# A change to a kernel

A Trainium2 kernel in raw Bass. Each change is traced through the code before it is run; then its result is given, and at the end why.

## The inputs

From the reference program:

~~~python
D_MODEL = 1024
BATCH = 1
SEQ = 1024
DEPTH = 1
DEC_BATCH = 8
DEC_SEQ = 1
PAST_LEN = 8192
PAGE_SIZE = 128
N_META = 16
RMS_EPS = 1e-6
MLA_HEADS = 16
Q_LORA = 384
KV_LORA = 256
NOPE_DIM = 64
ROPE_DIM = 32
V_DIM = D_MODEL // MLA_HEADS
ROPE_THETA = 10000.0
Q_BLOCK = 128
MLA_SCALE = (NOPE_DIM + ROPE_DIM) ** -0.5
NEG_BIG = -1e30
GDN_HEADS = 8
GDN_DK = 128
GDN_DV = D_MODEL // GDN_HEADS
GDN_KEY = GDN_HEADS * GDN_DK
GDN_VAL = GDN_HEADS * GDN_DV
GDN_QKV = 2 * GDN_KEY + GDN_VAL
CONV_W = 4
CHUNK = 64
N_GROUPS = 4
EXPERTS_PER_GROUP = 8
N_EXPERTS = N_GROUPS * EXPERTS_PER_GROUP
TOP_K = 2
D_EXPERT = 256
MOE_BLOCK = 128
OFF_KV = Q_LORA
OFF_QKV = OFF_KV + KV_LORA + ROPE_DIM
OFF_Z = OFF_QKV + GDN_QKV
OFF_B = OFF_Z + GDN_VAL
OFF_A = OFF_B + GDN_HEADS
OFF_GM = OFF_A + GDN_HEADS
OFF_GG = OFF_GM + D_MODEL
D_IN = OFF_GG + D_MODEL
IN_SPLITS = [OFF_KV, OFF_QKV, OFF_Z, OFF_B, OFF_A, OFF_GM, OFF_GG]
kernel_name = 'hybrid_mla_gdn_hmoe_step'
~~~

The reference program's inputs, by name, type and shape:

~~~text
x_prompt: float32 [1, 1024, 1024]
x_sample: float32 [8, 1, 1024]
cache_kv_latent: float32 [1, 640, 128, 256]
cache_k_rope: float32 [1, 640, 128, 32]
page_table: int32 [8, 64]
state_conv: float32 [1, 8, 3, 3072]
state_gdn: float32 [1, 8, 8, 128, 128]
meta_tokens: float32 [16, 1024]
norm_mix: float32 [1, 1024]
w_in: float32 [1, 1024, 6832]
q_norm: float32 [1, 384]
w_uq: float32 [1, 384, 16, 96]
kv_norm: float32 [1, 256]
w_uk: float32 [1, 256, 16, 64]
w_uv: float32 [1, 256, 16, 64]
conv_w: float32 [1, 4, 3072]
a_log: float32 [1, 8]
dt_bias: float32 [1, 8]
gdn_norm: float32 [1, 128]
w_out: float32 [1, 1024, 1024]
norm_ffn: float32 [1, 1024]
w_group: float32 [1, 1024, 4]
b_group: float32 [1, 4]
w_router: float32 [1, 1024, 32]
b_router: float32 [1, 32]
w_gate: float32 [1, 32, 1024, 256]
w_up: float32 [1, 32, 1024, 256]
w_down: float32 [1, 32, 256, 1024]
norm_final: float32 [1024]
~~~

## The kernel

This version passes the check below. Parts that the changes do not touch are left out, as marked.

~~~python
from contextlib import ExitStack
import concourse.bass as bass
from concourse import mybir
F32 = mybir.dt.float32
I32 = mybir.dt.int32
F32R = mybir.dt.float32r
BF16 = mybir.dt.bfloat16
ALU = mybir.AluOpType
ACT = mybir.ActivationFunctionType
AX_X = mybir.AxisListType.X
AX_XY = mybir.AxisListType.XY
P = 128
D = 1024
KD = D // P
NS = 8
# ... lines 16 to 18 left out
ROWS = NS + PROMPT
# ... lines 20 to 25 left out
QL = 384
KQ = QL // P
CL = 256
NOPE = 64
ROPE = 32
HALF = ROPE // 2
QK = NOPE + ROPE
CK = CL + ROPE
MLA_SCALE = QK ** -0.5
# ... lines 35 to 38 left out
PAGE_SETS = PAGES * PAGE // (P * PAGE_ROWS)
GH = 8
DK = 128
GC = 3 * GH
# ... lines 43 to 45 left out
GROUPS = 4
# ... lines 47 to 49 left out
BLOCKS = (2 * ROWS + EXPERTS * (P - 1) + P - 1) // P
# ... lines 51 to 54 left out
BANK = 512
# ... lines 56 to 70 left out
    def sb(self, name, shape, dt=F32):
        return self.stack.enter_context(self.nc.sbuf_tensor(name, shape, dt))
    def ps(self, name, shape):
        return self.stack.enter_context(self.nc.psum_tensor(name, shape, F32))
    def sem(self, name):
        self.sems.append(self.nc.alloc_semaphore(name=name))
        return self.sems[-1]
# ... lines 78 to 85 left out
    def link(ins):
        count[0] += 1
        ins.then_inc(sem, 1)
        eng.wait_ge(sem, count[0])
# ... lines 90 to 94 left out
        last = nc.tensor.matmul(out, lhs[a], rhs[b], start=(start and i == 0), stop=(stop and i == 2))
# ... lines 96 to 98 left out
    k.ident = k.sb("ident", [P, P])
# ... lines 100 to 106 left out
        turned = s.ps("vec_ps", [P, P])
# ... lines 108 to 131 left out
def project_input(k):
# ... lines 133 to 137 left out
    W = G3 * P
# ... lines 139 to 163 left out
    with k.scope() as s:
# ... lines 165 to 171 left out
        lat = s.sb("pi_lat", [P, 3, QL])
# ... lines 173 to 195 left out
        bias, rate = (s.sb(f"gg_{n}", [P, GH]) for n in ("bias", "rate"))
        gv, gneg, ge, gl = (s.sb(f"gg_{n}", [P, NB, GH]) for n in ("v", "neg_abs", "exp", "ln"))
        gtotal = s.sb("gg_total", [P, NT, GH])
        acc = s.ps("pi_acc", [P, 6, BANK])
        extra = s.ps("pi_extra", [P, 2, BANK])
        turned = extra[:].rearrange("p b (c t) -> p (b c) t", t=P)
# ... lines 202 to 209 left out
        acc_ready, acc_kept = s.sem("pi_acc_ready"), s.sem("pi_acc_kept")
        lat_out = [s.sem(f"pi_lat_out{i}") for i in range(3)]
        state_loaded, state_turned, state_kept = (s.sem(f"pi_state_{n}") for n in ("loaded", "turned", "kept"))
        zero_made, zeroed = s.sem("pi_zero_made"), s.sem("pi_zeroed")
        tap, conv_done, silu_done, sq_done, summed, logged, norm_ready, normed = (s.sem(f"pi_{n}") for n in (
            "tap", "conv_done", "silu_done", "sq_done", "summed", "logged", "norm_ready", "normed"))
# ... lines 216 to 223 left out
        with nc.Block() as block:
# ... lines 225 to 343 left out
                def turn(t):
                    n = TILES[t][1]
                    pe.wait_ge(scaled, t + 1)
                    if t:
                        pe.wait_ge(kept, t)
                    for c in range(KD):
                        last = nc.tensor.transpose(turned[:, c, 0:n], xn[0:n, t % 2, c * P:(c + 1) * P], k.ident[0:n, 0:n])
                    last.then_inc(turn_done, 1)
# ... lines 352 to 423 left out
            def _(dve):
                def split_weights(job, pieces=range(4)):
# ... lines 426 to 428 left out
                    for i in pieces:
                        mine = piece[:, i % 2, :, 0:n]
# ... lines 431 to 467 left out
                for b in range(2):
                    half = slice(b * (GC // 2), (b + 1) * (GC // 2))
# ... lines 470 to 564 left out
            def _(act):
# ... lines 566 to 588 left out
                def scale(t):
# ... lines 590 to 626 left out
                def inverse_root(j):
                    mine = nr[:, j % NR, :]
# ... lines 629 to 632 left out
                for u in range(ALLG):
# ... lines 634 to 640 left out
                    for b, (a0, a1) in enumerate(SPANS):
                        ps = acc[:, 3 * (u % 2) + b, 0:a1 - a0]
# ... lines 643 to 682 left out
def gdn_prompt(k):
    nc, d = k.nc, k.dram
    H2 = GH // 2
    Q = P // 2
# ... lines 687 to 689 left out
    with k.scope() as s:
# ... lines 691 to 701 left out
        M = s.sb("gp_M", [P, 2, H2, Q])
# ... lines 703 to 718 left out
        prods, taken, turned, owned, updated, faded, added = (s.sem(f"gs_{n}") for n in (
# ... lines 720 to 725 left out
        ks_done, vn_done, upd_done, out_done, summed = (s.sem(f"gp_{n}") for n in ("ks_done", "vn_done", "upd_done", "out_done", "summed"))
# ... lines 727 to 749 left out
        with nc.Block() as block:
# ... lines 751 to 985 left out
            def _(dve):
# ... lines 987 to 992 left out
                def scale(c):
# ... lines 994 to 1015 left out
                for b in range(-1, NT):
# ... lines 1017 to 1031 left out
                    def keep_out():
                        mine = zg[:, b % 2, 0, :, 0:nb]
# ... lines 1034 to 1098 left out
                    for l in range(1, LV[f]):
# ... lines 1100 to 1102 left out
                        for hv in range(2):
                            mine = xy[0:n, f % 2, hv, :, :, 0:w]
# ... lines 1105 to 1135 left out
            def _(pool):
                def mask(c):
                    n = size(c)
                    pool.wait_ge(decay_exp, c + 1)
                    mine = decay[0:n, :, 0:n]
# ... lines 1141 to 1145 left out
                for b in range(-1, NT):
# ... lines 1147 to 1161 left out
                    def gates():
                        mine = zg[:, b % 2, 0, :, 0:nb]
                        pool.wait_ge(zg_loaded[b % 2], 32 * (b // 2 + 1))
                        nc.gpsimd.tensor_tensor(mine, mine, zg[:, b % 2, 1, :, 0:nb], ALU.mult).then_inc(zg_made, 1)
                    def mix():
                        mine = zg[:, b % 2, 0, :, 0:nb]
# ... lines 1168 to 1198 left out
                    if f:
                        level(5)
                        pool.wait_ge(owned, f)
                        mine = Sh[:, (f - 1) % 2]
# ... lines 1203 to 1275 left out
def attend_prompt(k):
    nc, d = k.nc, k.dram
    PAIRS = HEADS // 2
    PER = 2 * NT
    U = PAIRS * PER
    W = PAIRS * NT
    STEPS = 7
# ... lines 1283 to 1287 left out
    with k.scope() as s:
# ... lines 1289 to 1292 left out
        gm, mix = s.sb("at_gm", [P, 2, ROWS]), s.sb("at_mix", [P, 2, ROWS])
        p = s.sb("at_p", [P, 3, PROMPT])
        pT = s.sb("at_pT", [P, 2, 2, NT, P])
        og = s.sb("at_og", [P, 2, P])
        tc, ts = (s.sb(f"at_{n}", [QK, BANK]) for n in ("tc", "ts"))
        mx, nm, l, il = (s.sb(f"at_{n}", [P, 2]) for n in ("mx", "nm", "l", "il"))
        sc = s.ps("at_sc", [P, 5, BANK])
# ... lines 1300 to 1310 left out
        place, gap = s.sb("at_place", [P, 2]), s.sb("at_gap", [P, PAGE_SETS, NS])
        placed, rows_made = s.sem("at_placed"), s.sem("at_rows_made")
        loaded, eyes, swapped = (s.sem(f"at_{n}") for n in ("loaded", "eyes", "swapped"))
# ... lines 1314 to 1316 left out
        scored, maxed, negated, expd, inverted, normed = (s.sem(f"at_{n}") for n in ("scored", "maxed", "negated", "expd", "inverted", "normed"))
        p_turned, pT_kept, valued, gated, mixed = (s.sem(f"at_{n}") for n in ("p_turned", "pT_kept", "valued", "gated", "mixed"))
# ... lines 1319 to 1347 left out
        with nc.Block() as block:
# ... lines 1349 to 1377 left out
            def _(pool):
# ... lines 1379 to 1402 left out
                def mix_in(w):
# ... lines 1404 to 1408 left out
                    mine = mix[:, hp % 2, r0:r0 + n]
# ... lines 1410 to 1420 left out
            def _(pe):
                def make(hp, step):
# ... lines 1423 to 1430 left out
                    if step < 4:
                        a, half = divmod(step, 2)
# ... lines 1433 to 1472 left out
                def turn(u, late):
                    n = shape(u)[3]
                    pe.wait_ge(normed, u + 1)
                    for g in range(first[u], first[u + 1]):
                        if (g - first[u] == 2) != late:
                            continue
                        if g >= 2:
                            pe.wait_ge(pT_kept, g - 1)
                        for j in range(groups[g][1], groups[g][2]):
                            k0, kn = keys(j)
                            last = nc.tensor.transpose(tp[0:kn, g % 2, j - groups[g][1], 0:n], p[0:n, u % 3, k0:k0 + kn], k.ident[0:n, 0:n])
                        last.then_inc(p_turned, 1)
# ... lines 1485 to 1534 left out
                for u in range(U + 3):
# ... lines 1536 to 1539 left out
                    if u < U:
                        hp, t, a = shape(u)[0:3]
                        if t == 0 and a == 0:
                            wait_kept(pe, hp, STEPS - 1)
# ... lines 1544 to 1555 left out
                    if u < U and has_middle(u):
                        pe.wait_ge(expd, u)
                        if hp + 1 < PAIRS:
                            wait_kept(pe, hp + 1, STEPS - 1)
                        scores(u, True).then_inc(scored, 1)
            @block.vector
            def _(dve):
                def take(hp, step):
# ... lines 1564 to 1567 left out
                    dve.wait_ge(mid_made, STEPS * hp + step + 1)
                    nc.vector.tensor_copy(keyT[0:NOPE, 2 * (hp % 2) + 1, c0 - NS:c1 - NS], mid[NOPE:P, :]).then_inc(mid_kept_v, 1)
                def softmax_max(u):
# ... lines 1571 to 1573 left out
                    nc.vector.reduce_max(mx[0:n, i:i + 1], scf[0:n, base:base + kl], AX_X).then_inc(maxed, 1)
                    dve.wait_ge(maxed, u + 1)
                    nc.vector.tensor_scalar(nm[0:n, i:i + 1], mx[0:n, i:i + 1], -MLA_SCALE, None, ALU.mult).then_inc(negated, 1)
                def normalise(u):
# ... lines 1578 to 1580 left out
                    nc.vector.reciprocal(il[0:n, i:i + 1], l[0:n, i:i + 1]).then_inc(inverted, 1)
                    dve.wait_ge(inverted, u + 1)
                    nc.vector.tensor_scalar(p[0:n, u % 3, 0:kl], p[0:n, u % 3, 0:kl], il[0:n, i:i + 1], None, ALU.mult).then_inc(normed, 1)
                def gate(w):
# ... lines 1585 to 1591 left out
                    nc.vector.tensor_tensor(og[:, w % 2, 0:n], op[:, 0:n], gm[:, hp % 2, r0:r0 + n], ALU.mult).then_inc(gated, 1)
                def page_rows(x):
# ... lines 1594 to 1596 left out
                    elif x == 1:
                        dve.wait_ge(rows_made, 1)
                        for i in range(4):
                            rows = slice(32 * i, 32 * i + 32)
                            last = nc.vector.tensor_tensor(gap[rows], table_f[rows, 2 * i + 1], table_f[rows, 2 * i], ALU.subtract)
                        last.then_inc(rows_made, 1)
                    elif x == 2:
                        dve.wait_ge(rows_made, 2)
                        for i in range(4):
                            rows = slice(32 * i, 32 * i + 32)
                            last = nc.vector.scalar_tensor_tensor(out=gap[rows], in0=gap[rows], scalar=place[rows, 0:1], in1=table_f[rows, 2 * i], op0=ALU.mult, op1=ALU.add)
                        last.then_inc(rows_made, 1)
                    else:
                        dve.wait_ge(rows_made, 3)
                        nc.vector.tensor_scalar(k.rows_of[:], gap[:], float(PAGE // PAGE_ROWS), place[:, 1:2], ALU.mult, ALU.add)
                def keep_latents(t):
# ... lines 1613 to 1615 left out
                    nc.vector.tensor_copy(k.latT[:, :, r0:r0 + n], tp[:, 0, 0:2, 0:n])
                    for i in range(4):
                        nc.vector.tensor_copy(keyT[NOPE:QK, i, c0 - NS:r0 + n - NS], tp[NOPE:QK, 0, 2, c0 - r0:n])
                    nc.vector.tensor_tensor(k.qlT[:, :, r0:r0 + n], tp[:, 1, 0:KQ, 0:n],
                                            k.vecT[:, V_Q:V_GDN].unsqueeze(2).to_broadcast([P, KQ, n]), ALU.mult).then_inc(lat_kept, 1)
                for t in range(AHEAD):
                    keep_latents(t)
                dve.wait_ge(loaded, 16)
                nc.vector.tensor_copy(future[:], future32[:])
                nc.vector.tensor_copy(eye[:], k.ident[:]).then_inc(eyes, 1)
                for j in range(NT):
# ... lines 1627 to 1630 left out
                    nc.vector.tensor_copy(val[0:n, j, 0:BANK], sc[0:n, 3 * (j % 2), :]).then_inc(v_kept_v, 1)
                    if j >= LATER:
                        take(0, j - LATER)
                for step in range(NT - LATER, STEPS):
# ... lines 1635 to 1647 left out
            def _(act):
                def take(hp, step):
                    mid = mid_of(hp, step)
                    act.wait_ge(mid_made, STEPS * hp + step + 1)
                    slot = 2 * (hp % 2)
                    if step < 4:
                        c0, c1 = HALVES[step % 2]
                        nc.scalar.copy(qT[:, slot + step // 2, c0:c1], mid).then_inc(mid_kept_a, 1)
                    elif step < 6:
                        c0, c1 = HALVES[step - 4]
                        nc.scalar.copy(keyT[0:NOPE, slot, c0 - NS:c1 - NS], mid[0:NOPE, :]).then_inc(mid_kept_a, 1)
                    else:
                        q = mid[:, 0:2 * HEAD_ROWS].rearrange("p (a r) -> p a r", a=2)
                        for a in range(2):
                            nc.scalar.copy(k.q0N[a * NOPE:(a + 1) * NOPE, hp, :], q[0:NOPE, a, 0:NS])
                        for a in range(2):
                            nc.scalar.copy(keyT[0:NOPE, slot + a, 0:META], mid[a * NOPE:(a + 1) * NOPE, 2 * HEAD_ROWS:2 * HEAD_ROWS + META])
                        nc.scalar.copy(qT[:, slot:slot + 2, 0:HEAD_ROWS], q).then_inc(mid_kept_a, 1)
                def keep_turned(u):
                    n = shape(u)[3]
                    w, a = divmod(u, 2)
                    for g in range(first[u], first[u + 1]):
                        x0, x1 = groups[g][1:]
                        act.wait_ge(p_turned, g + 1)
                        if w >= 2 and g == first[u]:
                            act.wait_ge(valued, w - 1)
                        if x0 == 0:
                            last = nc.scalar.copy(pT[0:META, w % 2, a, 0, 0:n], tp[0:META, g % 2, 0, 0:n])
                        lo = max(x0, 1)
                        if x1 > lo:
                            last = nc.scalar.copy(pT[:, w % 2, a, lo:x1, 0:n], tp[:, g % 2, lo - x0:x1 - x0, 0:n])
                        last.then_inc(pT_kept, 1)
                for j in range(2):
                    n = CHUNKS[j][1]
                    act.wait_ge(v_made, j + 1)
                    nc.scalar.copy(val[0:n, j, BANK:], sc[0:n, 3 * (j % 2) + 1, :]).then_inc(v_kept_a, 1)
                act.wait_ge(wq_loaded, 16 * KQ)
                w = k.wuq[:].rearrange("p c h n -> p (c h) n")
                nc.scalar.copy(w[:, :, QK:QK + HALF], w[:, :, NOPE + HALF:QK])
                nc.scalar.copy(w[:, :, QK + HALF:P], w[:, :, NOPE:NOPE + HALF]).then_inc(swapped, 1)
                for j in range(2, NT):
                    n = CHUNKS[j][1]
                    act.wait_ge(v_made, j + 1)
                    nc.scalar.copy(val[0:n, j, BANK:], sc[0:n, 3 * (j % 2) + 1, :]).then_inc(v_kept_a, 1)
                    if j >= LATER:
                        take(0, j - LATER)
                for step in range(NT - LATER, STEPS):
                    take(0, step)
                for u in range(U + 2):
                    if u >= 2:
                        keep_turned(u - 2)
                    if u < U:
                        hp, t, a, n, kl, base = shape(u)
                        i = u % 2
                        act.wait_ge(negated, u + 1)
                        if u >= 3:
                            act.wait_ge(p_turned, first[u - 2])
                        nc.scalar.activation(p[0:n, u % 3, 0:kl], scf[0:n, base:base + kl], ACT.Exp, bias=nm[0:n, i:i + 1], scale=MLA_SCALE,
                                             accum_out=l[0:n, i:i + 1]).then_inc(expd, 1)
                        if step_of(u):
                            take(*step_of(u))
def attend_sample(k):
# ... lines 1710 to 1787 stand in the diff
                    if u >= 2:
                        pe.wait_ge(wukT_kept, u - 1)
                    for x in range(4):
                        j, c = 2 * u + x // 2, x % 2
                        last = nc.tensor.transpose(tw[:, u % 2, x * P:(x + 1) * P], k.wuk[:, c, j * P:(j + 1) * P], k.ident[:])
                    last.then_inc(wukT_made, 1)
                nc.tensor.transpose(sc[:, 1, 0:NS], k.new_row[:, 0:P], k.ident[0:NS, 0:NS])
                nc.tensor.transpose(sc[:, 1, NS:2 * NS], k.new_row[:, P:2 * P], k.ident[0:NS, 0:NS])
                nc.tensor.transpose(sc[0:ROPE, 1, 2 * NS:3 * NS], k.new_row[:, CL:CK], k.ident[0:NS, 0:NS]).then_inc(q_made, 1)
                pe.wait_ge(wukT_kept, 4)
                for c in range(2):
                    for h in range(HEADS):
                        j, a = divmod(h, 2)
                        into = ppf if a else vp
                        last = nc.tensor.matmul(into[:, c * KD * NS + j:(c + 1) * KD * NS:KD], wukT[a * NOPE:(a + 1) * NOPE, j, c * P:(c + 1) * P],
# ... lines 1803 to 1823 stand in the diff
                        else:
# ... lines 1825 to 1838 stand in the diff
                    pe.wait_ge(expd, t + 1)
# ... lines 1840 to 1855 stand in the diff
                for t in range(STEPS):
                    score(t, 0)
# ... lines 1858 to 1875 stand in the diff
                nc.vector.memset(q4[:], 0.0).then_inc(q_cleared, 1)
                nc.vector.memset(qrb[:], 0.0).then_inc(q_cleared, 1)
# ... lines 1878 to 1884 stand in the diff
                dve.wait_ge(q_made, 1)
                nc.vector.tensor_copy(newT[:], sc[:, 1, 0:2 * NS].rearrange("p (c x) -> p c x", c=2))
# ... lines 1887 to 1947 stand in the diff
                def keep_p(t):
# ... lines 1949 to 1956 stand in the diff
                spread(nc.scalar.copy, (2, 3)).then_inc(q_spread_a, 1)
# ... lines 1958 to 1969 stand in the diff
        rows = k.dram[name][0].rearrange("e (p c) n -> e p (c n)", p=P)
        sp.dma_start(to[:, i, :], rows[bass.ds(e, 1)].rearrange("e p n -> p (e n)")).then_inc(k.w_loaded[i], 16)
def load_down(k, sp, b, i):
    e = sp.value_load(k.block_expert[0:1, b:b + 1], min_val=0, max_val=EXPERTS - 1)
    rows = k.dram["w_down"][0].rearrange("e (p c) n -> e p (c n)", p=P)
    sp.dma_start(k.wd[:, i, :], rows[bass.ds(e, 1)].rearrange("e p n -> p (e n)")).then_inc(k.d_loaded[i], 16)
def project_output(k):
    nc, d = k.nc, k.dram
    NL = GROUPS + EXPERTS
    with k.scope() as s:
        w = s.sb("po_w", [P, KD, D])
        mix = s.sb("po_mix", [P, KD, ROWS])
        wr = s.sb("po_wr", [P, KD, NL])
        br = s.sb("po_br", [P, NL])
        nf = s.sb("po_nf", [P, D])
        x, h = k.resid, s.sb("po_h", [P, 2, D])
        square = s.sb("po_square", [P, D])
        hT = s.sb("po_hT", [P, 2, KD, P])
        ss, mean, inv, rstd = (s.sb(f"po_{n}", [P, NT]) for n in ("ss", "mean", "inv", "rstd"))
        before = s.sb("ro_before", [P, P])
        iota, lane = s.sb("ro_iota", [P, 64]), s.sb("ro_lane", [P, 1])
# ... lines 1991 to 1997 left out
        le, se, M, pos = (s.sb(f"ro_{n}", [P, EXPERTS]) for n in ("le", "se", "m", "pos"))
# ... lines 1999 to 2011 left out
        acc = s.ps("po_acc", [P, 2, 2, BANK])
        turned = s.ps("po_turned", [P, KD, P])
        lps = s.ps("po_lps", [P, BANK])
        rank_ps = s.ps("ro_rank", [P, BANK])
        MIX_PARTS = [(0, 2), (2, 5), (5, NT)]
        loaded, w_loaded, mix_loaded = s.sem("po_loaded"), [[s.sem(f"po_w_loaded{b}{i}") for i in range(4)] for b in range(2)], [s.sem(f"po_mix_loaded{i}") for i in range(3)]
        x_loaded, rows_loaded, route_loaded = s.sem("po_x_loaded"), s.sem("po_rows_loaded"), s.sem("ro_loaded")
        stored = [s.sem(f"po_stored{i}") for i in range(2)]
        made, added, squared, meaned, inverted, rooted, normed, turn_done, hT_kept, routed, logits_kept = (
            s.sem(f"po_{n}") for n in ("made", "added", "squared", "meaned", "inverted", "rooted", "normed", "turned",
# ... lines 2022 to 2028 left out
        with nc.Block() as block:
            @block.sync
            def _(sp):
                def load_w(b, i):
                    cols = slice(b * BANK, (b + 1) * BANK)
                    sp.dma_start(w[:, 2 * i:2 * i + 2, cols], d["w_out"][0][2 * i * P:(2 * i + 2) * P, cols].rearrange("(c p) n -> p c n", p=P)).then_inc(w_loaded[b][i], 16)
                def load_mix(i):
                    a, e = MIX_PARTS[i]
                    rows = slice(TILES[a][0], TILES[e - 1][0] + TILES[e - 1][1])
# ... lines 2038 to 2046 left out
                sp.dma_start(nf[:], d["norm_ffn"][0].partition_broadcast(P)).then_inc(loaded, 16)
                sp.dma_start(wr[:, :, 0:GROUPS], d["w_group"][0].rearrange("(c p) n -> p c n", p=P)).then_inc(loaded, 16)
                sp.dma_start(wr[:, :, GROUPS:NL], d["w_router"][0].rearrange("(c p) n -> p c n", p=P)).then_inc(loaded, 16)
                sp.dma_start(br[:, 0:GROUPS], d["b_group"][0].partition_broadcast(P)).then_inc(loaded, 16)
                sp.dma_start(br[:, GROUPS:NL], d["b_router"][0].partition_broadcast(P)).then_inc(loaded, 16)
# ... lines 2052 to 2065 left out
            def _(pool):
                def scatter(t):
# ... lines 2068 to 2072 left out
                    for i in range(2):
                        nc.gpsimd.indirect_dma_start(
                            out=d["slot_token"], out_offset=bass.IndirectOffsetOnAxis(ap=sparse_i[0:n, t, i:i + 1], axis=0),
                            in_=token[0:n, t:t + 1], in_offset=None).then_inc(scattered, 16)
# ... lines 2077 to 2081 left out
                for t, (r0, n) in enumerate(TILES):
                    pool.wait_ge(normed, t + 1)
                    pool.dma_start(d["ffn_in"][r0:r0 + n, :], h[0:n, t % 2, :]).then_inc(stored[t % 2], 16)
# ... lines 2085 to 2090 left out
                nc.gpsimd.indirect_dma_start(out=slots[:], out_offset=None, in_=d["slot_token"].rearrange("(r p) o -> r (p o)", p=P),
                                             in_offset=bass.IndirectOffsetOnAxis(ap=row_i[0:BLOCKS, 0:1], axis=0)).then_inc(slots_loaded, 16)
                pool.wait_ge(stored[0], 16 * 5)
                pool.wait_ge(stored[1], 16 * 4)
# ... lines 2095 to 2097 left out
                nc.gpsimd.indirect_dma_start(out=k.x[0][:], out_offset=None, in_=d["ffn_in"],
                                             in_offset=bass.IndirectOffsetOnAxis(ap=k.idx[0][:, 0:1], axis=0),
# ... lines 2100 to 2102 left out
            def _(pe):
                def turn(t):
                    n = TILES[t][1]
                    pe.wait_ge(normed, t + 1)
                    if t:
                        pe.wait_ge(hT_kept, t)
                    for c in range(KD):
                        last = nc.tensor.transpose(turned[:, c, 0:n], h[0:n, t % 2, c * P:(c + 1) * P], k.ident[0:n, 0:n])
                    last.then_inc(turn_done, 1)
                def route(t):
                    n = TILES[t][1]
                    pe.wait_ge(hT_kept, t + 1)
                    if t == 0:
                        pe.wait_ge(loaded, 16 * 5)
# ... lines 2117 to 2152 left out
                nc.tensor.matmul(lps[0:1, 0:BLOCKS], bef[0:BLOCKS, :], k.ident[0:BLOCKS, 0:BLOCKS], start=True, stop=True).then_inc(found_turned, 1)
                pe.wait_ge(slots_kept, 1)
                nc.tensor.transpose(rank_ps[:, 2 * EXPERTS:2 * EXPERTS + BLOCKS], slots_f[:], k.ident[0:BLOCKS, 0:BLOCKS]).then_inc(slots_turned, 1)
            @block.vector
            def _(dve):
                V = nc.vector
                link = chained(dve, step)
                def first_of(out, x, top, width, n):
                    mine = s4 if width == GROUPS else se
# ... lines 2162 to 2167 left out
                def select(t):
# ... lines 2169 to 2182 left out
                    V.tensor_tensor(M[0:n], a, b, ALU.add).then_inc(counted, 1)
                def place(t):
# ... lines 2185 to 2284 left out
def experts(k):
# ... lines 2286 to 2290 left out
    with k.scope() as s:
# ... lines 2292 to 2301 left out
        stored = [s.sem(f"ex_stored{i}") for i in range(2)]
# ... lines 2303 to 2321 left out
        with nc.Block() as block:
# ... lines 2323 to 2345 left out
            def _(pool):
                def gather(b, i):
# ... lines 2348 to 2353 left out
                    nc.gpsimd.indirect_dma_start(out=x[i][:], out_offset=None, in_=d["ffn_in"],
                                                 in_offset=bass.IndirectOffsetOnAxis(ap=idx[i][:, 0:1], axis=0),
# ... lines 2356 to 2361 left out
            def _(pe):
                def turn(b, i):
                    pe.wait_ge(gathered[i], (b - i) * 8 + 16)
                    if not fixed(b) or b >= 1:
                        pe.wait_ge(x_kept_a, b)
                        pe.wait_ge(x_kept_v, b)
                    for c in range(KD):
                        last = nc.tensor.transpose(xps[:, c // 4, c % 4, :], x[i][:, c:D:KD], k.ident[:])
                    last.then_inc(x_turned, 1)
# ... lines 2371 to 2428 left out
def combine(k):
    nc, d = k.nc, k.dram
    with k.scope() as s:
# ... lines 2432 to 2437 left out
        gathered, stored = ([s.sem(f"co_{n}{i}") for i in range(3)] for n in ("gathered", "stored"))
        half, added, squared, meaned, inverted, rooted, normed = (s.sem(f"co_{n}") for n in (
            "half", "added", "squared", "meaned", "inverted", "rooted", "normed"))
        with nc.Block() as block:
# ... lines 2442 to 2453 left out
            def _(pool):
                for t, (r0, n) in enumerate(TILES):
                    if t >= 3:
                        pool.wait_ge(added, t - 2)
                    for j in range(2):
                        nc.gpsimd.indirect_dma_start(out=y[j][t % 3][0:n, :], out_offset=None, in_=d["expert_out"],
                                                     in_offset=bass.IndirectOffsetOnAxis(ap=k.dest[0:n, j, t:t + 1], axis=0)).then_inc(gathered[t % 3], 16)
            @block.vector
            def _(dve):
# ... lines 2463 to 2468 left out
                def scale(t):
# ... lines 2470 to 2506 left out
        k.q0T = k.sb("q0T", [QK, HEADS, NS])
# ... lines 2508 to 2516 left out
            k.wuv = both.sb("wuv", [P, 2, D])
# ... lines 2518 to 2523 left out
                k.latT = s.sb("latT", [P, 2, ROWS])
# ... lines 2525 to 2604 left out
~~~

## The check

Each version is built for the chip and then run in the instruction-level simulator with its race detector on. The run must end, and the outputs must be finite and agree with the reference within bounds. A version can fail by a data race, a semaphore race, a deadlock, NaN or inf, wrong values, a read of memory that it has not written, or a refusal by the build. The simulator fills memory that was never written with NaN and refuses most reads of bytes that still belong to an earlier tile.

## Change 1, to the kernel above

~~~diff
--- before.py
+++ after.py
@@ -1710,78 +1710,84 @@
     nc, d = k.nc, k.dram
     R, G = PAGE_ROWS, PAGE_SETS
     STEPS = 2 * G
+    SLOT = 10
     W = HEADS
     Q = 32
     CB = CL // Q
-    RH = R // 2
-    HC = RH * Q
+    HB = CB // 2
+    HC = HB * Q
     with k.scope() as s:
         rep = s.sb("as_rep", [NS, 2, P])
-        qlat = s.sb("as_qlat", [P, 2, NS * W])
-        qrb = s.sb("as_qrb", [P, 2, P])
-        q4 = s.sb("as_q4", [P, CB + 1, NS, Q])
-        lat = s.sb("as_lat", [P, 3, 4, R * CL])
-        rop = s.sb("as_rop", [P, 3, 4, R * ROPE])
-        spare = lat[:, 2].rearrange("p b n -> p (b n)")
-        wukT = spare[:, 0:KD * CL].rearrange("p (j n) -> p j n", j=KD)
-        latT = s.sb("as_latT", [P, 2, 4, RH * CL])
-        ropT = s.sb("as_ropT", [P, 2, 4, RH * ROPE])
-        pr = s.sb("as_p", [P, R, 4, Q])
-        pT = s.sb("as_pT", [P, R, P])
+        place = s.sb("as_place", [P, 2])
+        qlat = s.sb("as_qlat", [P, 2, NS, 2, W])
+        qrb = s.sb("as_qrb", [P, 2, 4, 2, W])
+        q4 = s.sb("as_q4", [P, CB + 1, NS, 2, W])
+        lat = s.sb("as_lat", [P, SLOT, R * CL])
+        rop = s.sb("as_rop", [P, SLOT, R * ROPE])
+        wukT = lat[:, SLOT - 1, :].rearrange("p (j n) -> p j n", j=KD)
+        latT = s.sb("as_latT", [P, 2, 4, R, HC])
+        ropT = s.sb("as_ropT", [P, 4, R * ROPE])
+        pr = s.sb("as_p", [P, R, 2, Q])
+        pT = s.sb("as_pT", [P, R, 4, 2, W])
         acc = s.sb("as_acc", [P, 2, CL])
         m, nm, corr, rs = (s.sb(f"as_{n}", [P, 2, 2]) for n in ("m", "nm", "corr", "rs"))
         mh = s.sb("as_mh", [P, 1])
-        l = s.sb("as_l", [P, 2])
+        l, top, ntop, part, whole = (s.sb(f"as_{n}", [P, 2]) for n in ("l", "top", "ntop", "part", "whole"))
+        swap, pair = s.sb("as_swap", [P, 4, 2, W]), s.sb("as_pair", [P, P])
         newT = s.sb("as_newT", [P, 2, NS])
         newR = s.sb("as_newR", [P, 2])
-        accT = s.sb("as_accT", [P, 2, 2, P])
+        accT = s.sb("as_accT", [P, 2, 2, 4, W])
         gm, mix, og = (s.sb(f"as_{n}", [P, KD, NS]) for n in ("gm", "mix", "og"))
-        sc = s.ps("as_s", [P, 4, BANK])
+        sc = s.ps("as_s", [P, 2, BANK])
         pp = s.ps("as_pp", [P, R, P])
         vp = s.ps("as_v", [P, BANK])
-        tw = sc[:, 2:4, :]
+        tw = s.ps("as_o", [P, 2, BANK])
         ppf = pp[:].rearrange("p r n -> p (r n)")
         loaded = s.sem("as_loaded")
-        pages = [s.sem(f"as_pages{i}") for i in range(3)]
+        pages = [s.sem(f"as_pages{i}") for i in range(SLOT // 2)]
         wukT_made, wukT_kept, q_made, q_kept, new_made, new_kept = (s.sem(f"as_{n}") for n in (
             "wukT_made", "wukT_kept", "q_made", "q_kept", "new_made", "new_kept"))
         q_cleared, q_spread_a, q_spread_v = s.sem("as_q_cleared"), s.sem("as_q_spread_a"), s.sem("as_q_spread_v")
+        pT_cleared, merged = s.sem("as_pT_cleared"), s.sem("as_merged")
         turned, scored = s.sem("as_turned"), s.sem("as_scored")
         halfmax, maxed, negated, corred, expd = (s.sem(f"as_{n}") for n in ("halfmax", "maxed", "negated", "corred", "expd"))
-        p_turned, p_kept, pv_done, acc_kept = (s.sem(f"as_{n}") for n in (
-            "p_turned", "p_kept", "pv_done", "acc_kept"))
-        fin_v, fin_p, stored = (s.sem(f"as_fin_{n}") for n in ("v", "p", "stored"))
+        p_turned, p_kept, pv_done, acc_kept, summed = (s.sem(f"as_{n}") for n in (
+            "p_turned", "p_kept", "pv_done", "acc_kept", "summed"))
+        fin_v, fin_p, fin_a, stored = (s.sem(f"as_fin_{n}") for n in ("v", "p", "a", "stored"))
         lat_rows = d["cache_kv_latent"].rearrange("a g (q r) c -> (a g q) (r c)", r=R)
         rop_rows = d["cache_k_rope"].rearrange("a g (q r) c -> (a g q) (r c)", r=R)
         def spread(copy, blocks):
             for y in blocks:
-                into, of = slice(Q * y, Q * y + Q), slice(0, Q)
+                into = slice(Q * y, Q * y + Q)
                 for x in range(4):
                     of = slice(Q * x, Q * x + Q)
-                    last = copy(q4[into, x:CB:4, :, 0:W], qlat[of].rearrange("p c (b h) -> p c b h", b=NS))
-                last = copy(q4[into, CB, :, 0:W], k.q0T[NOPE:QK].rearrange("p h b -> p b h"))
+                    copy(q4[into, x:CB:4, :, y % 2, :], qlat[of, :, :, 0, :])
+                last = copy(q4[into, CB, :, y % 2, :], k.q0T[NOPE:QK].rearrange("p h b -> p b h"))
             return last
         with nc.Block() as block:
             @block.sync
             def _(sp):
                 sp.dma_start(rep[:], d["c_rep"]).then_inc(loaded, 16)
+                sp.dma_start(place[:], d["c_place"]).then_inc(loaded, 16)
                 sp.dma_start(gm[:], d["projT"][GM0:GM0 + KD, :, 0:NS].rearrange("c p r -> p c r")).then_inc(loaded, 16)
                 sp.dma_start(mix[:], d["mixT"][:, :, 0:NS].rearrange("c p r -> p c r")).then_inc(loaded, 16)
-                sp.wait_ge(fin_v, 6)
+                sp.wait_ge(fin_v, 10)
                 sp.dma_start(d["mixT"][:, :, 0:NS].rearrange("c p r -> p c r"), mix[:]).then_inc(stored, 16)
                 sp.wait_ge(stored, 16)
             @block.gpsimd
             def _(pool):
+                nc.gpsimd.memset(pT[:], 0.0).then_inc(pT_cleared, 1)
                 for t in range(STEPS):
-                    if t == 2:
-                        pool.wait_ge(q_made, 2)
-                    if t >= 3:
-                        pool.wait_ge(pv_done, t - 2)
                     for b4 in range(4):
-                        b = 4 * (t % 2) + b4
+                        n, b = 4 * t + b4, 4 * (t % 2) + b4
+                        y = n % SLOT
+                        if n == SLOT - 1:
+                            pool.wait_ge(q_made, 2)
+                        if n >= SLOT:
+                            pool.wait_ge(pv_done, (n - SLOT) // 4 + 1)
                         at = bass.IndirectOffsetOnAxis(ap=k.rows_of[:, t // 2, b:b + 1], axis=0)
-                        nc.gpsimd.indirect_dma_start(out=lat[:, t % 3, b4, :], out_offset=None, in_=lat_rows, in_offset=at).then_inc(pages[t % 3], 16)
-                        nc.gpsimd.indirect_dma_start(out=rop[:, t % 3, b4, :], out_offset=None, in_=rop_rows, in_offset=at).then_inc(pages[t % 3], 16)
+                        nc.gpsimd.indirect_dma_start(out=lat[:, y, :], out_offset=None, in_=lat_rows, in_offset=at).then_inc(pages[y // 2], 16)
+                        nc.gpsimd.indirect_dma_start(out=rop[:, y, :], out_offset=None, in_=rop_rows, in_offset=at).then_inc(pages[y // 2], 16)
             @block.tensor
             def _(pe):
                 for u in range(4):
@@ -1803,21 +1809,21 @@
                                                 k.q0N[a * NOPE:(a + 1) * NOPE, j, :], start=True, stop=True)
                 last.then_inc(q_made, 1)
                 def new_token():
-                    pe.wait_ge(loaded, 16 * 3)
+                    pe.wait_ge(loaded, 16 * 4)
                     pe.wait_ge(q_kept, 1)
                     for q in range(2):
-                        nc.tensor.matmul(sc[:, 0, q:q + 1], qrb[:, q, :], newR[:, q:q + 1], start=(q == 0), stop=False, skip_group_check=True)
+                        nc.tensor.matmul(sc[:, 0, q:q + 1], qrb[:, q].rearrange("p b y h -> p (b y h)"), newR[:, q:q + 1], start=(q == 0), stop=False, skip_group_check=True)
                     for c in range(2):
                         for b in range(NS):
                             q, b4 = divmod(b, 4)
-                            nc.tensor.matmul(sc[32 * b4:32 * b4 + W, 0, q:q + 1], qlat[:, c, b * W:(b + 1) * W], newT[:, c, b:b + 1],
+                            nc.tensor.matmul(sc[32 * b4:32 * b4 + 32, 0, q:q + 1], qlat[:, c, b].rearrange("p y h -> p (y h)"), newT[:, c, b:b + 1],
                                              start=False, stop=(c == 1), skip_group_check=True)
                     for q in range(2):
                         last = nc.tensor.matmul(vp[:, q * CL:(q + 1) * CL], rep[:, q, :], k.new_row[:, 0:CL], start=True, stop=True)
                     last.then_inc(new_made, 1)
                 def score(t, half):
                     q = t % 2
-                    pe.wait_ge(turned, 2 * t + half + 1)
+                    pe.wait_ge(turned, 4 * t + 2 * half + 2)
                     if half == 0:
                         if t:
                             pe.wait_ge(expd, t)
@@ -1825,14 +1831,12 @@
                             pe.wait_ge(new_kept, 1)
                             pe.wait_ge(q_spread_a, 1)
                             pe.wait_ge(q_spread_v, 1)
-                    tile_lat = latT[:, half].rearrange("p b (r c) -> p b r c", r=RH)
-                    tile_rop = ropT[:, half].rearrange("p b (r c) -> p b r c", r=RH)
-                    for cj in range(CB + 1):
-                        for y in range(4):
-                            mine = slice(Q * y, Q * y + Q)
+                    for cj in range(half * HB, CB + 1 if half else HB):
+                        for g in range(2):
+                            mine = slice(64 * g, 64 * g + 64)
                             for b4 in range(4):
-                                moving = tile_lat[mine, b4, :, cj * Q:(cj + 1) * Q] if cj < CB else tile_rop[mine, b4]
-                                last = nc.tensor.matmul(sc[Q * b4:Q * b4 + Q, y, half * HC:(half + 1) * HC], q4[mine, cj, 4 * q + b4, :], moving,
+                                moving = ropT[mine, b4] if cj == CB else latT[mine, half, b4, :, (cj - half * HB) * Q:(cj - half * HB + 1) * Q]
+                                last = nc.tensor.matmul(sc[Q * b4:Q * b4 + Q, g, 0:R * Q], q4[mine, cj, 4 * q + b4].rearrange("p y h -> p (y h)"), moving,
                                                         start=(cj == 0), stop=(cj == CB))
                     last.then_inc(scored, 1)
                 def turn_p(t):
@@ -1840,16 +1844,16 @@
                     if t:
                         pe.wait_ge(p_kept, t)
                     for r in range(R):
-                        last = nc.tensor.transpose(pp[:, r, :], pr[:, r].rearrange("p y x -> p (y x)"), k.ident[:])
+                        last = nc.tensor.transpose(pp[:, r, :], pr[:, r].unsqueeze(2).to_broadcast([P, 2, 2, Q]), k.ident[:])
                     last.then_inc(p_turned, 1)
                 def values(t):
-                    y = t % 3
                     pe.wait_ge(p_kept, t + 1)
                     if t:
                         pe.wait_ge(acc_kept, t)
                     for r in range(R):
                         for b4 in range(4):
-                            last = nc.tensor.matmul(vp[32 * b4:32 * b4 + W, 0:CL], pT[:, r, 32 * b4:32 * b4 + W], lat[:, y, b4, r * CL:(r + 1) * CL],
+                            last = nc.tensor.matmul(vp[32 * b4:32 * b4 + 32, 0:CL], pT[:, r, b4].rearrange("p y h -> p (y h)"),
+                                                    lat[:, (4 * t + b4) % SLOT, r * CL:(r + 1) * CL],
                                                     start=(r == 0), stop=(r == R - 1))
                     last.then_inc(pv_done, 1)
                 new_token()
@@ -1858,18 +1862,23 @@
                     score(t, 1)
                     turn_p(t)
                     values(t)
+                pe.wait_ge(maxed, STEPS)
+                pe.wait_ge(merged, 3)
+                nc.tensor.matmul(sc[:, 0, 0:2], swap[:].rearrange("p b y h -> p (b y h)"), m[:, :, 0], start=True, stop=True).then_inc(fin_p, 1)
                 pe.wait_ge(fin_v, 3)
+                nc.tensor.matmul(sc[:, 1, 0:2], pair[:], l[:], start=True, stop=True).then_inc(fin_p, 1)
+                pe.wait_ge(fin_v, 7)
                 for q in range(2):
                     for c in range(2):
                         last = nc.tensor.transpose(pp[:, 2 * q + c, :], acc[:, q, c * P:(c + 1) * P], k.ident[:])
                 last.then_inc(fin_p, 1)
-                pe.wait_ge(fin_v, 4)
+                pe.wait_ge(fin_v, 8)
                 for j in range(KD):
                     for c in range(2):
                         for a in range(2):
                             h = 2 * j + a
-                            last = nc.tensor.matmul(sc[a * NOPE:(a + 1) * NOPE, 0, j * NS:(j + 1) * NS], k.wuv[:, c, h * NOPE:(h + 1) * NOPE],
-                                                    accT[:, :, c, h::32], start=(c == 0), stop=(c == 1))
+                            last = nc.tensor.matmul(vp[a * NOPE:(a + 1) * NOPE, j * NS:(j + 1) * NS], k.wuv[:, c, h * NOPE:(h + 1) * NOPE],
+                                                    accT[:, :, c, :, h], start=(c == 0), stop=(c == 1))
                 last.then_inc(fin_p, 1)
             @block.vector
             def _(dve):
@@ -1878,7 +1887,8 @@
                 dve.wait_ge(q_cleared, 2)
                 for b in range(NS):
                     q, b4 = divmod(b, 4)
-                    nc.vector.tensor_copy(qrb[32 * b4:32 * b4 + 32, q, 32 * b4:32 * b4 + W], k.q0T[NOPE:QK, :, b])
+                    for y in range(2):
+                        nc.vector.tensor_copy(qrb[32 * b4:32 * b4 + 32, q, b4, y, :], k.q0T[NOPE:QK, :, b])
                 for u in range(4):
                     dve.wait_ge(wukT_made, u + 1)
                     nc.vector.tensor_copy(wukT[:, 2 * u:2 * u + 2, :], tw[:, u % 2, :].rearrange("p (j c) -> p j c", j=2)).then_inc(wukT_kept, 1)
@@ -1887,61 +1897,85 @@
                 for b in range(NS):
                     q, b4 = divmod(b, 4)
                     nc.vector.tensor_copy(newR[32 * b4:32 * b4 + 32, q:q + 1], sc[0:ROPE, 1, 2 * NS + b:2 * NS + b + 1])
-                nc.vector.memset(l[:], 1.0)
                 dve.wait_ge(q_made, 2)
-                nc.vector.tensor_copy(qlat[:, :, 0::2], vp[:, 0:2 * KD * NS].rearrange("p (c x) -> p c x", c=2))
-                nc.vector.tensor_copy(qlat[:, :, 1::2], ppf[:, 0:2 * KD * NS].rearrange("p (c x) -> p c x", c=2)).then_inc(q_kept, 1)
+                for y in range(2):
+                    nc.vector.tensor_copy(qlat[:, :, :, y, 0::2], vp[:, 0:2 * KD * NS].rearrange("p (c b j) -> p c b j", c=2, b=NS))
+                    last = nc.vector.tensor_copy(qlat[:, :, :, y, 1::2], ppf[:, 0:2 * KD * NS].rearrange("p (c b j) -> p c b j", c=2, b=NS))
+                last.then_inc(q_kept, 1)
                 dve.wait_ge(q_kept, 1)
                 spread(nc.vector.tensor_copy, (0, 1)).then_inc(q_spread_v, 1)
+                ident = k.ident[:].rearrange("p (b y h) -> p b y h", b=4, y=2)
+                for y in range(2):
+                    nc.vector.tensor_copy(swap[:, :, y, :], ident[:, :, 1 - y, :]).then_inc(merged, 1)
+                dve.wait_ge(merged, 2)
+                nc.vector.tensor_tensor(pair[:], swap[:].rearrange("p b y h -> p (b y h)"), k.ident[:], ALU.add).then_inc(merged, 1)
                 def keep_new():
                     dve.wait_ge(new_made, 1)
+                    for q in range(2):
+                        nc.vector.tensor_scalar(l[:, q:q + 1], place[:, 0:1], -1.0, 1.0, ALU.mult, ALU.add)
                     nc.vector.tensor_copy(m[:, :, 0], sc[:, 0, 0:2])
                     nc.vector.tensor_copy(acc[:].rearrange("p q n -> p (q n)"), vp[:]).then_inc(new_kept, 1)
-                def turn(t, half):
-                    y = t % 3
+                def turn(t, half, z):
+                    n = 4 * t + 2 * z
+                    y = n % SLOT
                     if half == 0:
-                        dve.wait_ge(pages[y], (t // 3 + 1) * (8 * 16))
-                    if t:
+                        dve.wait_ge(pages[y // 2], (n // SLOT + 1) * (4 * 16))
+                    if t and z == 0:
                         dve.wait_ge(scored, 2 * (t - 1) + half + 1)
-                    for b4 in range(4):
-                        nc.vector.transpose(latT[:, half, b4, :], lat[:, y, b4, half * RH * CL:(half + 1) * RH * CL])
-                        last = nc.vector.transpose(ropT[:, half, b4, :], rop[:, y, b4, half * RH * ROPE:(half + 1) * RH * ROPE])
+                    last = nc.vector.transpose(latT[:, half, 2 * z:2 * z + 2],
+                                               lat[:, y:y + 2, :].rearrange("p b (r c) -> p b r c", r=R)[:, :, :, half * HC:(half + 1) * HC])
+                    if half:
+                        last = nc.vector.transpose(ropT[:, 2 * z:2 * z + 2], rop[:, y:y + 2, :])
                     last.then_inc(turned, 1)
                 def total(t):
                     q, x = t % 2, (t // 2) % 2
                     dve.wait_ge(expd, t + 1)
                     nc.vector.scalar_tensor_tensor(out=l[:, q:q + 1], in0=l[:, q:q + 1], scalar=corr[:, q, x:x + 1], in1=rs[:, q, x:x + 1],
-                                                   op0=ALU.mult, op1=ALU.add)
+                                                   op0=ALU.mult, op1=ALU.add).then_inc(summed, 1)
                 def collect(t):
                     q, x = t % 2, (t // 2) % 2
                     dve.wait_ge(pv_done, t + 1)
                     nc.vector.scalar_tensor_tensor(out=acc[:, q, :], in0=acc[:, q, :], scalar=corr[:, q, x:x + 1], in1=vp[:, 0:CL],
                                                    op0=ALU.mult, op1=ALU.add).then_inc(acc_kept, 1)
                 keep_new()
+                turn(0, 0, 0)
+                turn(0, 0, 1)
                 for t in range(STEPS):
                     q, x = t % 2, (t // 2) % 2
-                    turn(t, 0)
-                    turn(t, 1)
+                    turn(t, 1, 0)
+                    turn(t, 1, 1)
                     if t:
                         total(t - 1)
                         collect(t - 1)
+                    if t + 1 < STEPS:
+                        turn(t + 1, 0, 0)
                     dve.wait_ge(scored, 2 * t + 2)
                     nc.vector.tensor_reduce(mh[:], sc[:, :, 0:R * Q], AX_XY, ALU.max).then_inc(halfmax, 1)
                     dve.wait_ge(halfmax, t + 1)
                     nc.vector.tensor_tensor(m[:, q, 1 - x:2 - x], mh[:], m[:, q, x:x + 1], ALU.max).then_inc(maxed, 1)
                     dve.wait_ge(maxed, t + 1)
                     nc.vector.tensor_scalar(nm[:, q, x:x + 1], m[:, q, 1 - x:2 - x], -MLA_SCALE, None, ALU.mult).then_inc(negated, 1)
+                    if t + 1 < STEPS:
+                        turn(t + 1, 0, 1)
                 total(STEPS - 1)
                 collect(STEPS - 1)
                 link = chained(dve, fin_v)
+                dve.wait_ge(fin_p, 1)
+                link(nc.vector.tensor_tensor(top[:], m[:, :, 0], sc[:, 0, 0:2], ALU.max))
+                link(nc.vector.tensor_scalar(ntop[:], top[:], -MLA_SCALE, None, ALU.mult))
+                dve.wait_ge(fin_a, 2)
+                dve.wait_ge(summed, STEPS)
+                link(nc.vector.tensor_tensor(l[:], l[:], part[:], ALU.mult))
+                dve.wait_ge(fin_p, 2)
+                link(nc.vector.reciprocal(whole[:], sc[:, 1, 0:2]))
+                link(nc.vector.tensor_tensor(whole[:], whole[:], part[:], ALU.mult))
                 dve.wait_ge(acc_kept, STEPS)
-                link(nc.vector.reciprocal(l[:], l[:]))
-                link(nc.vector.tensor_scalar(acc[:, 0, :], acc[:, 0, :], l[:, 0:1], None, ALU.mult))
-                link(nc.vector.tensor_scalar(acc[:, 1, :], acc[:, 1, :], l[:, 1:2], None, ALU.mult))
-                dve.wait_ge(fin_p, 1)
-                link(nc.vector.tensor_copy(accT[:], pp[:, 0:4, :].rearrange("p (q c) x -> p q c x", q=2)))
-                dve.wait_ge(fin_p, 2)
-                link(nc.vector.tensor_tensor(og[:], sc[:, 0, 0:KD * NS].rearrange("p (c b) -> p c b", c=KD), gm[:], ALU.mult))
+                link(nc.vector.tensor_scalar(acc[:, 0, :], acc[:, 0, :], whole[:, 0:1], None, ALU.mult))
+                link(nc.vector.tensor_scalar(acc[:, 1, :], acc[:, 1, :], whole[:, 1:2], None, ALU.mult))
+                dve.wait_ge(fin_p, 3)
+                link(nc.vector.tensor_reduce(accT[:].rearrange("p q c b h -> p (q c b) h"), pp[:, 0:4, :].rearrange("p z (b y h) -> p (z b) h y", b=4, y=2), AX_X, ALU.add))
+                dve.wait_ge(fin_p, 4)
+                link(nc.vector.tensor_tensor(og[:], vp[:, 0:KD * NS].rearrange("p (c b) -> p c b", c=KD), gm[:], ALU.mult))
                 link(nc.vector.tensor_tensor(mix[:], mix[:], og[:], ALU.add))
             @block.scalar
             def _(act):
@@ -1949,8 +1983,11 @@
                     act.wait_ge(p_turned, t + 1)
                     if t:
                         act.wait_ge(pv_done, t)
-                    for half in range(2):
-                        last = nc.scalar.copy(pT[:, RH * half:RH * (half + 1), :], pp[:, RH * half:RH * (half + 1), :])
+                    else:
+                        act.wait_ge(pT_cleared, 1)
+                    for y in range(4):
+                        mine = slice(Q * y, Q * y + Q)
+                        last = nc.scalar.copy(pT[mine, :, :, y % 2, :], pp[mine].rearrange("p r (b y h) -> p r b y h", b=4, y=2)[:, :, :, y % 2, :])
                     last.then_inc(p_kept, 1)
                 act.wait_ge(q_cleared, 1)
                 act.wait_ge(q_kept, 1)
@@ -1958,12 +1995,17 @@
                 for t in range(STEPS):
                     q, x = t % 2, (t // 2) % 2
                     act.wait_ge(negated, t + 1)
+                    if t >= 2:
+                        act.wait_ge(summed, t - 1)
                     nc.scalar.activation(corr[:, q, x:x + 1], m[:, q, x:x + 1], ACT.Exp, bias=nm[:, q, x:x + 1], scale=MLA_SCALE).then_inc(corred, 1)
                     if t:
                         act.wait_ge(p_turned, t)
-                    nc.scalar.activation(pr[:].rearrange("p r y x -> p y r x"), sc[:, :, 0:R * Q].rearrange("p y (r x) -> p y r x", r=R), ACT.Exp,
+                    nc.scalar.activation(pr[:].rearrange("p r g i -> p g r i"), sc[:, :, 0:R * Q].rearrange("p g (r i) -> p g r i", r=R), ACT.Exp,
                                          bias=nm[:, q, x:x + 1], scale=MLA_SCALE, accum_out=rs[:, q, x:x + 1]).then_inc(expd, 1)
                     keep_p(t)
+                act.wait_ge(fin_v, 2)
+                for q in range(2):
+                    nc.scalar.activation(part[:, q:q + 1], m[:, q, 0:1], ACT.Exp, bias=ntop[:, q:q + 1], scale=MLA_SCALE).then_inc(fin_a, 1)
 def load_expert(k, sp, b, i):
     e = sp.value_load(k.block_expert[0:1, b:b + 1], min_val=0, max_val=EXPERTS - 1)
     for to, name in ((k.wg, "w_gate"), (k.wu, "w_up")):
~~~

### Trace

1. Hunks in order.
   - Sizes: SLOT=10, HB=CB//2, HC=HB*Q. `lat`/`rop` become ten page slots. `wukT` moves to slot 9. `latT` is split by latent half, and `ropT` is single.
   - `qlat`, `qrb`, `q4`, `pT`, `accT` gain a parity axis y. `pr` has two groups. New: `place`, `top`, `ntop`, `part`, `whole`, `swap`, `pair`.
   - PSUM: `sc` has 2 banks and `tw` its own 2. Semaphores: five `pages`, plus `pT_cleared`, `merged`, `summed`, `fin_a`.
   - `spread`, sync loads, gather loop, `new_token`, `score`, `turn_p`, `values` and PE tail change.
   - DVE: copies, `turn`, interleaving and the merge tail change. ACT: `keep_p`, the `summed` wait and the `part` activations.

2. Sizes. `wukT` splits a slot of R*CL into KD rows of 256 as before, so 2048 = R*256 and R=8. With 8192 past rows G=8, STEPS=16 and n runs 0..63. `lat` falls from 98304 to 81920 bytes per partition and `rop` from 12288 to 10240. `latT` stays 32768 and `pr` falls to 2048; the additions are about 3 KiB, so SBUF shrinks. PSUM: sc 2 + pp 2 + vp 1 + tw 2 = 7 banks, and before it was 4+2+1 = 7.

3. Could a page wait be met by another lap's increments? Each slot gets 32 and each pair 64. The wait is `(n // SLOT + 1) * (4 * 16)`: n=0 waits 64 on pages[0], n=10 waits 128 on pages[0], n=62 waits 448 on pages[1]. n is even, so y and y+1 share a semaphore and lap. Page n+10 waits `pv_done` for the step of page n, and that step's values follow all its `turned` waits. The counts cannot mix, and the same wait protects `lat` and `rop` from overwriting.

4. `wukT` lives in slot 9. Page n=9 waits `q_made` 2, which the head matmuls raise after their last read of `wukT`. Slots 0..8 do not overlap it.

5. `turned`. DVE order is turn(0,0,0), turn(0,0,1), then per step turn(t,1,0), turn(t,1,1), turn(t+1,0,0), turn(t+1,0,1). Half 0 of step t ends at 4t+2 and half 1 at 4t+4, matching `4 * t + 2 * half + 2`. Overwriting `latT` half 0 for t+1 waits scored 2t+1, and half 1 waits 2t. `ropT` is read only in half 1 and rewritten only under that second wait.

6. Does the early turn deadlock? turn(t+1,0,1) needs pages 4t+6 and 4t+7. Page 4t+7 waits pv_done (4t-3)//4+1 = t. DVE has already passed collect(t-1), which needs pv_done t. turn(t+1,0,0) needs only t-1. For t=1, pages 10 and 11 wait pv_done 1, already met. For t=15 there is no turn. No cycle results.

7. Score meaning. `q4` is cleared, then partition block y gets only column parity y%2. A 64-row product in group g therefore yields, at row 32*b4+16*yp+h, the score of token block 2g+yp. Columns are (r,i), 256 of one bank. Row tiles g=0 and g=1 write separate banks `sc[:, g]`, so the row-tile collision in the Trainium skill's PSUM page does not arise. Start is only at cj=0 and half 1 continues the group. `x:CB:4` gives blocks x and x+4, namely c=0 and 1, matching `qlat`.

8. `qlat` source order: the head matmul writes c*64+j+8b, read as (c b j), even heads from vp and odd from ppf. Shapes are [P,2,8,8] on both sides. ACT and PE wait `q_kept`, raised on the last copy. `qrb` is cleared with `q_cleared` 2 waited before its copies.

9. Probabilities. `turn_p` feeds (g, duplicate, i), 128 columns, so output partition block 2g+dup holds all rows. `keep_p` takes parity y%2 for block y. Other parity bytes of `pT` are zero from the Pool memset, and ACT waits `pT_cleared` before its first write. PE reads after `p_kept`. Is the stride-0 four-dimensional transpose input legal? The SBUF page describes operands as a start address and up to 4-D step/count pairs; this has three free dims, and nothing printed forbids it. The DVE transposes into `latT` are [P,2,8,128] on both sides with innermost runs of four 32-blocks, also within three free dims.

10. Online softmax state. m[q,1-x] at t overwrites what ACT read at t-2; DVE waited expd t in total(t-1). corr/rs reuse four steps back is covered by `summed` t-1, behind collect(t-3) in DVE order. That wait precedes negated t+1 in DVE order, so it adds no cycle. At t=15, x=1, so m index 0 is final, as the tail reads it.

11. New token. Both parities start m from its score; l is 1-place[:,0]. attend_prompt uses that column to choose table page 2i or 2i+1 in a 32-row block, and a page covers 128/8 = 16 partitions, so it is the parity. l counts the token once. Does `acc` count it twice? That depends on whether `c_rep` is zero on rows 16..31 of each block; the constant is left out. `place` is loaded before `loaded` 64, hence before `new_made`.

12. Tail counts. fin_v: top 1, ntop 2, l 3, reciprocal 4, whole 5, acc 6 and 7, accT 8, og 9, mix 10. PE waits 3, 7, 8; sync waits 10; ACT waits 2. fin_p runs swap 1, pair 2, transposes 3, output 4, matching DVE. fin_a reaches 2. `swap` exchanges parities, and `pair`=swap+identity sums them. acc*part/whole-sum is the standard merge. `merged` 3 guards both matrices.

13. Tail memory. sc[:,0] is rewritten after expd 16 and maxed 16. vp is rewritten after fin_v 8, behind acc_kept 16. The accT reduce has input (z b),h,y = [P,16,16,2] and output [P,16,16]; z stride 128 = 4*32 merges. The rhs accT[:, :, c, :, h] gives b=4q+b4, eight columns. Each two-input DVE operation has at most one PSUM tensor.

14. Weighing. No printed line yields a race, cycle or stale read. Residual risks are the unseen `c_rep` (wrong values) and a builder objection to the broadcast transpose input. The riskiest new access is ten-slot reuse, closed by `pool.wait_ge(pv_done, (n - SLOT) // 4 + 1)`. The forecast is a pass.

Verdict before the run: it passes the check (chance of passing: 77 in 100).

### Result

The version was refused by the build.

~~~text
AssertionError: matmul: the stationary operand (lhsT) lowers to [[512, 128], [32, 2], [0, 2], [1, 32]], which must be a [K, M] pattern with exactly one free dimension (got 4 dims including the partition dim); slice or rearrange lhsT so its free dims merge (the compiler back end: "RHS AP can only have one free dimension")
  line 2571, in decoder_step: attend_sample(k)
  line 1791, in attend_sample: @block.tensor
  line 1863, in _: turn_p(t)
  line 1847, in turn_p: last = nc.tensor.transpose(pp[:, r, :], pr[:, r].unsqueeze(2).to_broadcast([P, 2, 2, Q]), k.ident[:])
~~~

## Trying a fix

Step 9 reached the refused operand and asked whether it is legal. The message's steps 32, 0 and 1 are `g`, the duplicate and `i` in `pr[:, r].unsqueeze(2).to_broadcast([P, 2, 2, Q])`; `lhsT` may have one free dimension, so the repair duplicates through four output slices.

~~~diff
--- before.py
+++ after.py
@@ -1845,5 +1845,6 @@
                         pe.wait_ge(p_kept, t)
                     for r in range(R):
-                        last = nc.tensor.transpose(pp[:, r, :], pr[:, r].unsqueeze(2).to_broadcast([P, 2, 2, Q]), k.ident[:])
+                        for y in range(4):
+                            last = nc.tensor.transpose(pp[Q * y:Q * y + Q, r, :], pr[:, r, y // 2, :], k.ident[:])
                     last.then_inc(p_turned, 1)
                 def values(t):
~~~

Each stationary operand becomes 32 contiguous columns, and block `y` of `pp` receives group `y // 2`, as `keep_p` expects. The last of 32 transposes still raises `p_turned` once, so counts and space stay equal. Output starts 0, 32, 64 and 96 are already used by `values`. The other changed stationary operands merge to one free dimension. Remaining risks are a later refusal, such as the multi-dimensional DVE transpose, and the unseen `c_rep`; a pass remains more likely. Chance of passing: 73 in 100.

The patched version was refused by the build.

~~~text
DOES NOT COMPILE: (Matmult: I-18488)Source Kernel "kernel:"File "kernel.py",line 1848 [INTERNAL_ERROR] [NCC_IBIR151] PSUM partition on transpose matrix multiplication outputs must be 0, got partition 32 instead!
[cut]
~~~

### A second try, on top of the first

The run shows that the first refusal, of the multi-dimensional `lhsT`, is gone; the first patch fell short by using an output form that the back end forbids. Line 1848 is the transpose inside `for y in range(4)`. For `y` equal to 0 its output starts at partition 0. For `y` equal to 1, `Q * y` is 32, the partition the message names; 64 and 96 would follow. The message is cut, but the rule is complete: a transpose output must start at partition 0. The duplicated blocks still need those starts, so the repair must use an ordinary matmul. `pr[:, r, y // 2, :]` as stationary operand against `k.ident` computes the same transposed block. The printed matmul in `values` already writes 32-row outputs at all four starts. No other transpose that the change touches starts above partition 0.

~~~diff
--- before.py
+++ after.py
@@ -1846,5 +1846,5 @@
                     for r in range(R):
                         for y in range(4):
-                            last = nc.tensor.transpose(pp[Q * y:Q * y + Q, r, :], pr[:, r, y // 2, :], k.ident[:])
+                            last = nc.tensor.matmul(pp[Q * y:Q * y + Q, r, :], pr[:, r, y // 2, :], k.ident[:], start=True, stop=True)
                     last.then_inc(p_turned, 1)
                 def values(t):
~~~

An ordinary matmul has no transpose flag for the rule to refuse, and the operand keeps one free dimension. Each product starts and stops its own group; clearing bits leaves the data of other `r` columns intact, and nothing accumulates later. Probabilities are finite, so the zeros of the identity add nothing. `p_turned` still rises once per step. The float32 product should stay within bounds. A later refusal or wrong values from the unseen `c_rep` remain possible, but less likely than a pass. Chance of passing: 77 in 100.

The patched version passed the check.

The run confirms that four ordinary matmuls per `r` pass the build and the check; the patched version was not run on a chip. The patch cures both refusals and keeps the rest of the change, with one instruction per `r` becoming four; no other place needs mending. "must use an ordinary matmul" is false: a transpose of 128 stored, mergeable columns could fill every block from partition 0.

## Why change 1 failed

The deciding rule comes from the first message: the stationary operand must be a `[K, M]` pattern with exactly one free dimension. For a transpose that operand is the data: the TensorE page of the Trainium skill gives `out = in.T @ identity`. A step of 0 between nonzero steps cannot merge. Before the change, `pr[:, r].rearrange("p y x -> p (y x)")` merged its dimensions. The second run adds a rule from its own message: a transpose output must start at partition 0. An ordinary float32 matmul, as in the second patch, is free of it.

On a chip. The build refuses this version, so no program exists and nothing reaches a chip.

The trace in hindsight. Step 9 met the faulty operand, counted three free dimensions, and closed with "nothing printed forbids it". It used the general 4-D operand layout of the SBUF page and never asked which matmul operand the transpose input is. Step 14 kept a builder objection to this input as a residual risk, yet ranked the ten-slot reuse as the riskiest new access, which the result contradicts. The printed code gave a warning: the stationary operands `qrb[:, q]`, `qlat[:, c, b]`, `q4[mine, cj, 4 * q + b4]`, `pT[:, r, b4]` and `swap[:]` are all flattened to one free dimension. The broadcast one is not, while moving operands such as `accT[:, :, c, :, h]` keep several.

The unseen `c_rep`, the other residual risk of step 14, gave no wrong values in the run of the patched version.

Step 1 is wrong that `accT` gains a parity axis. It goes from `[P, 2, 2, P]` to `[P, 2, 2, 4, W]`, half the size, after the reduction sums the parities. Step 2's "about 3 KiB" of additions is nearer 2 KiB: 1024 bytes for `qlat`, 512 each for `swap` and `pair`, and a few small tiles. SBUF still shrinks.

To carry over. When a change feeds a broadcast, sliced or reordered view to a matmul or transpose, write the lowered steps and counts of the stationary operand (for a transpose, the data) and check that its free dimensions merge into one. A step of 0 between nonzero steps does not merge. For a transpose, check also that the output starts at partition 0.
